# A change to a kernel

A Trainium2 kernel in raw Bass. Each change is traced through the code before it is run; then its result is given, and at the end why.

## The inputs

From the reference program:

~~~python
D_MODEL = 1024
BATCH = 1
SEQ = 256
DEPTH = 2
CHUNK = 64
N_MIXERS = 3
ROPE_THETA = 500000.0
EPS = 1e-6
NEG = -1e30
SWA_HEADS = 16
SWA_KV_HEADS = 2
SWA_HEAD_DIM = 64
SWA_WINDOW = 128
SWA_WINDOW_CHUNKS = SWA_WINDOW // CHUNK
SWA_ROT_DIM = SWA_HEAD_DIM // 4
SWA_QKV_DIM = (SWA_HEADS + 2 * SWA_KV_HEADS) * SWA_HEAD_DIM
SSM_D_INNER = 2 * D_MODEL
SSM_HEAD_DIM = 64
SSM_HEADS = SSM_D_INNER // SSM_HEAD_DIM
SSM_GROUPS = 8
SSM_STATE = 128
SSM_CONV = 4
SSM_BLOCK = CHUNK
SSM_CONV_DIM = SSM_D_INNER + 2 * SSM_GROUPS * SSM_STATE
SSM_IN_DIM = SSM_D_INNER + SSM_CONV_DIM + SSM_HEADS
MLA_HEADS = 16
MLA_Q_RANK = 768
MLA_KV_RANK = 256
MLA_NOPE_DIM = 64
MLA_ROPE_DIM = 32
MLA_V_DIM = 64
MLA_Q_BLOCK = 128
MLA_DOWN_DIM = MLA_Q_RANK + MLA_KV_RANK + MLA_ROPE_DIM
D_FF = 3584
N_EXPERTS = 8
TOP_K = 2
kernel_name = 'hybrid_swa_ssd_mla_moe_trunk'
~~~

The reference program's inputs, by name, type and shape:

~~~text
x: float32 [1, 256, 1024]
positions: int32 [1, 256]
ln_mix: float32 [2, 1024]
ln_ffn: float32 [2, 1024]
ln_final: float32 [1024]
swa_w_qkv: float32 [1, 1024, 1280]
swa_b_qkv: float32 [1, 1280]
swa_sinks: float32 [1, 16]
swa_w_o: float32 [1, 1024, 1024]
ssm_w_in: float32 [1, 1024, 6176]
ssm_conv_w: float32 [1, 4, 4096]
ssm_conv_b: float32 [1, 4096]
ssm_dt_bias: float32 [1, 32]
ssm_a_log: float32 [1, 32]
ssm_d: float32 [1, 32]
ssm_norm: float32 [1, 2048]
ssm_w_out: float32 [1, 2048, 1024]
mla_w_down: float32 [0, 1024, 1056]
mla_q_norm: float32 [0, 768]
mla_kv_norm: float32 [0, 256]
mla_w_uq: float32 [0, 768, 1536]
mla_w_ukv: float32 [0, 256, 2048]
mla_w_o: float32 [0, 1024, 1024]
ffn_w_gu: float32 [1, 1024, 7168]
ffn_w_down: float32 [1, 3584, 1024]
moe_w_router: float32 [1, 1024, 8]
moe_w_gu: float32 [1, 8, 1024, 7168]
moe_w_down: float32 [1, 8, 3584, 1024]
~~~

## The kernel

This version passes the check below. Parts that the changes do not touch are left out, as marked.

~~~python
import math
from contextlib import ExitStack
import numpy as np
import concourse.bass as bass
from concourse import mybir
ALU = mybir.AluOpType
ACT = mybir.ActivationFunctionType
F32 = mybir.dt.float32
F32R = mybir.dt.float32r
I32 = mybir.dt.int32
BF16 = mybir.dt.bfloat16
AXX = mybir.AxisListType.X
AXXY = mybir.AxisListType.XY
P = 128
T = 256
TT = T // P
D = 1024
KD = D // P
# ... lines 19 to 31 left out
KI = DI // P
G, REP, N = 8, 4, 128
# ... lines 34 to 36 left out
E = 8
RING = 6
# ... lines 39 to 52 stand in the diff
    ctx = ExitStack()
    def sb(name, shape, dt=F32):
        align = ALIGN if math.prod(shape[1:]) >= ALIGN // 4 else 32
        return ctx.enter_context(nc.sbuf_tensor(name, shape, dt, align_bytes=align))
    def sem(name):
        return ctx.enter_context(nc.semaphore(name))
    with ctx:
# ... lines 60 to 86 left out
        GR0, SO0, MOE0 = Z0 + 8, Z0 + 8 + 2 * G, Z0 + 8 + 2 * G + KI // 2
# ... lines 88 to 96 left out
        decay_mov, decay_stat, after, ident_r = phase(
            decay_mov=((TT, REP, P), F32R), decay_stat=((2, 3, P), F32R), after=((P,), F32R), ident_r=((P,), F32R))
# ... lines 99 to 102 left out
        chunk_used = sem("chunk_used")
        e_loaded = [sem(f"e_loaded{r}") for r in range(ERING)]
        def loads_until(n):
            return sum(16 * len(stream[m]) for m in range(n % RING, n + 1, RING))
        def chunk(n, w):
            return tuple(v[:, n % SPLIT, 0:SLOT // w * w].rearrange("p (k n) -> p k n", n=w) for v in (w_hi, w_lo))
        h = sb("h", [P, TT, D])
        xs = sb("xs", [P, TT, D])
        ident = sb("ident", [P, P])
# ... lines 112 to 118 stand in the diff
        cwT = sb("cwT", [P, CONV, CT])
        sinks_in = sb("sinks_in", [P, HEADS])
        sinks = sb("sinks", [P, HEADS])
# ... lines 122 to 129 left out
        column = trig[:].rearrange("p a t f -> p (a t f)")
        sm = sb("sm", [P, TT, 4, HEADS])
        dts = sb("dts", [P, 12, 2 * SH])
        rt = sb("rt", [P, 16, TT * E])
        acol = dts[:, 10:12].rearrange("p a b -> p (a b)")
        root_table = sb("root_table", [P, 8])
        zeros = sb("zeros", [P, 512])
        choice = sb("choice", [P, 2, TT, E])
        by_choice = sb("by_choice", [P, 2, TT, E])
# ... lines 139 to 147 stand in the diff
            oT_hi=((PAIRS, T), F32R), bias_q1=((512,), F32), mask_pair=((2 * CH,), BF16))
        oT_lo, = phase(oT_lo=((PAIRS, T), F32R))
# ... lines 150 to 160 left out
        z, _, acc, Xdt, arg, yg_T, sq_acc, XC_last, U = phase(
# ... lines 162 to 168 left out
        m_sg, m_hh, m_hT_a, m_hT_b, xgT, sel_first, logits_T, _, xg, yg, gain_row, cmp8 = phase(
            m_sg=((3, 512), F32), m_hh=((3, 512), F32), m_hT_a=((4, 3, P), F32), m_hT_b=((3, 3, P), F32),
            xgT=((KD, CAP), F32), sel_first=((TT, P), F32), logits_T=((T,), F32), under_xg=((4224,), F32),
            xg=((D,), F32), yg=((D,), F32), gain_row=((D,), F32), cmp8=((2, TT, E * E), F32))
# ... lines 173 to 177 left out
        bank = [ctx.enter_context(nc.psum_tensor(f"bank{i}", [P, 512], F32)) for i in range(8)]
        GATE, UP, DOWN = (0, 1, 2), (3, 4, 5), (6, 7, 5)
        FIRST_AT = [(6, 0), (5, 0), (5, 1), (4, 0), (4, 1), (4, 2), (3, 0), (3, 1)]
# ... lines 181 to 195 stand in the diff
            return (m_hT_a, k // 4, k % 4) if k < 16 else (m_hT_b, (k - 16) // 3, (k - 16) % 3)
        def place_of(head):
            return (head % 2) * PAIRS + head // 2
        x0_loaded, x1_loaded, ident_ready, gains0_loaded, gains0_T = map(
            sem, ("x0_loaded", "x1_loaded", "ident_ready", "gains0_loaded", "gains0_T"))
        gains0_sb, inv_ready = sem("gains0_sb"), sem("inv_ready")
# ... lines 202 to 214 left out
        c_dt, c_nabs, c_e, c_u1, c_ln, c_ea, c_dtA, c_acol, c_z, c_zs = map(
            sem, ("c_dt", "c_nabs", "c_e", "c_u1", "c_ln", "c_ea", "c_dtA", "c_acol", "c_z", "c_zs"))
        c_dt_parts, c_dt_sb = sem("c_dt_parts"), sem("c_dt_sb")
        c_sums, c_sumsT, c_parts, c_stat, c_abx, c_exp0 = map(
            sem, ("c_sums", "c_sumsT", "c_parts", "c_stat", "c_abx", "c_exp0"))
        c_proj, c_u, c_pad, c_conv, c_xc, c_xT, c_cb, c_abc, c_xd, c_exp, c_m, c_y, c_yadd = map(
            sem, ("c_proj", "c_u", "c_pad", "c_conv", "c_xc", "c_xT", "c_cb", "c_abc", "c_xd",
# ... lines 222 to 239 stand in the diff
        block = ctx.enter_context(nc.Block())
        @block.sync
        def _(sp):
            sp.dma_start(gains0[0:16, :], ln_mix.rearrange("l (k p) -> (l k) p", p=P)).then_inc(gains0_loaded, 16)
# ... lines 244 to 264 left out
            def expert_loads(at, e, a, b):
                for c in range(a, b):
                    sp.wait_ge(chunk_used, at * LAYER_CHUNKS + (MOE0 + c - ERING + 1))
                    expert_load(e, c)
            for c in range(RING):
                sp.wait_ge(lo_ready, MOE0 + c - RING + 1)
                expert_load(0, c)
# ... lines 272 to 283 stand in the diff
            sp.wait_ge(out_stored, 16 * TT)
        @block.gpsimd
        def _(pool_e):
            pool_e.memset(ident[:], 0.0)
            pool_e.drain()
            pool_e.affine_select(out=ident[:], in_=ident[:], compare_op=ALU.not_equal, fill=1.0, base=0,
                                 pattern=[[-1, P]], channel_multiplier=1).then_inc(ident_ready, 1)
            pool_e.memset(zeros[:], 0.0).then_inc(zeros_ready, 1)
# ... lines 292 to 295 left out
            pool_e.memset(ones[:], 1.0)
# ... lines 297 to 304 stand in the diff
            pool_e.affine_select(out=tri_lt[:], in_=tri_lt[:], compare_op=ALU.is_ge, fill=0.0, base=-1,
                                 pattern=[[1, P]], channel_multiplier=-1)
            pool_e.affine_select(out=jlt[:], in_=jlt[:], compare_op=ALU.is_ge, fill=0.0, base=-1,
# ... lines 308 to 311 left out
            for dst, a in ((bias_kv, 1024), (bias_q0, 0), (bias_q1, 512)):
                pool_e.dma_start(dst, swa_b_qkv[0, a:a + dst.shape[-1]].partition_broadcast(P)).then_inc(bias_loaded, 16)
            for dst, src in ((sinks_in, swa_sinks), (dtb, ssm_dt_bias), (alog, ssm_a_log), (dsk, ssm_d)):
                pool_e.dma_start(dst[:], src[0].partition_broadcast(P)).then_inc(bc_loaded, 16)
            pool_e.dma_start(rw[:], moe_w_router[0].rearrange("(k p) e -> p k e", p=P)).then_inc(bc_loaded, 16)
# ... lines 317 to 322 stand in the diff
            for i in range(ROUNDS * E * CAP // P):
# ... lines 324 to 334 stand in the diff
                pool_e.wait_ge(c_yTsb, 2 * g + 2)
# ... lines 336 to 339 left out
            pool_e.wait_ge(rows_ready, TT)
            pool_e.wait_ge(r_slots, 1)
            for t in range(TT):
                for i in range(2):
# ... lines 344 to 362 stand in the diff
                act.dma_start(h[:, t], x[0, t * P:(t + 1) * P]).then_inc(loaded, 16)
            for a, src in ((0, ln_ffn), (16, ssm_norm), (32, ssm_conv_b)):
                rows = src.rearrange("l (k p) -> (l k) p", p=P)
                act.dma_start(vecs[a:a + rows.shape[0], :], rows).then_inc(vec_loaded, 16)
# ... lines 367 to 597 left out
            act.wait_ge(r_max, 1)
            act.activation(rt[:, 2], rt[:, 1], ACT.Exp).then_inc(r_exp, 1)
            for k in range(KD):
                act.wait_ge(first_mm, FIRST_DONE[k])
# ... lines 602 to 667 stand in the diff
            act.activation(st[:, 4, 4:6], st[:, 4, 2:4], ACT.Sqrt).then_inc(sqrt_done, 1)
        @block.tensor
        def _(pe):
# ... lines 671 to 894 left out
            for k in range(KD):
                q = 32 * (k % 4)
                ins = pe.matmul(bank[6][q:q + SH, 0:T], dtw[:, k, :], hT[:, k, :], start=(k < 4), stop=(k >= 4),
                                tile_position=(0, q))
# ... lines 899 to 1057 left out
            pe.matmul(counts, ones[:], chosen[:, 1, :], start=False, stop=True).then_inc(r_cnt, 1)
            turn(2, 6)
            pe.wait_ge(sel_ready, 1)
            for k in range(KD):
                for t in range(TT):
                    ins = pe.matmul(first_rows[k], h[:, t, k * P:(k + 1) * P], sel_first[:, t, 0:CAP],
# ... lines 1064 to 1098 stand in the diff
                    ins.then_inc(chunk_used, 1)
# ... lines 1100 to 1163 stand in the diff
                dve.tensor_scalar(src[:, 2:4], src[:, 0:2], 1.0 / n, EPS, ALU.mult, ALU.add).then_inc(var, 1)
# ... lines 1165 to 1243 left out
            inv = inverse(st[:, 0], sqrt_done, 1)
# ... lines 1245 to 1357 left out
            def residual(t, n, ready):
                dve.wait_ge(*ready)
                hh = h[:, t, 512 * n:512 * (n + 1)]
# ... lines 1361 to 1485 left out
            def decay_parts():
# ... lines 1487 to 1498 left out
# ... lines 1499 to 1505 stand in the diff
                dve.tensor_tensor(decay_mov, arg[:, 2, 0:TT].unsqueeze(2).to_broadcast([P, TT, REP, P]),
                                  of_head.unsqueeze(1).unsqueeze(3).to_broadcast([P, TT, REP, P]),
# ... lines 1508 to 1575 left out
            for t in range(TT):
                dve.wait_ge(*((so_first, 1), (chunk_used, SO0 + KI // 2))[t])
                for n in range(2):
                    hh = h[:, t, 512 * n:512 * (n + 1)]
                    dve.scalar_tensor_tensor(hh, bank[2 * t + n][:], i[:, t:t + 1], hh, ALU.mult,
                                             ALU.add).then_inc(h_done, 1)
            r2 = [rt[:, i] for i in range(16)]
            r3 = [rt[:, i].rearrange("p (t e) -> p t e", t=TT) for i in range(16)]
# ... lines 1584 to 1601 left out
            inv = inverse(st[:, 3], sqrt_done, 4)
            dve.wait_ge(column_ready, 1)
            dve.wait_ge(r_cnt, 1)
            dve.scalar_tensor_tensor(rt[:, 11, 0:TT], r3[5][:, :, 0], -FAR, place[:, :, 0], ALU.mult, ALU.add)
            dve.drain()
            for t in range(TT):
# ... lines 1608 to 1633 stand in the diff
            dve.drain()
            dve.tensor_copy(slots_i[:], slots[:]).then_inc(r_slots, 1)
            dve.wait_ge(ffn_gain_loaded, 16)
# ... lines 1637 to 1706 stand in the diff
            i = root(4, D, st[:, 4], var_done, sqrt_done, 1, 5)
            dve.wait_ge(gain_loaded, 16)
# ... lines 1709 to 1727 left out
~~~

## The check

Each version is built for the chip and then run in the instruction-level simulator with its race detector on. The run must end, and the outputs must be finite and agree with the reference within bounds. A version can fail by a data race, a semaphore race, a deadlock, NaN or inf, wrong values, a read of memory that it has not written, or a refusal by the build. The simulator fills memory that was never written with NaN and refuses most reads of bytes that still belong to an earlier tile.

## Change 1, to the kernel above

~~~diff
--- before.py
+++ after.py
@@ -39,14 +39,19 @@
 SPLIT = 3
 FAR = 4096.0
 SLOT = 2048
+QUAD = 32
 CAP = 96
+SMALL = 64
 ROUNDS = -(-T // CAP)
-QUAD = 32
+RANK_AT = (0, 5, 1, 2, 6, 3, 4, 7)
+LARGE = 5
+GROUPS = tuple(CAP // QUAD if r < LARGE else SMALL // QUAD for r in RANK_AT)
+ROUND_ROWS = E * CAP
 BLOCKS = 4
 SETS = ((0, 512), (4 * 512, 384))
 ERING = 12
 LAYER_CHUNKS = 48
-CLEARED = ROUNDS * E * CAP // P + (ROUNDS - 1) * E + 1
+CLEARED = 2 * (ROUNDS * E * CAP // P + 1)
 def build(nc, x, positions, ln_mix, ln_ffn, ln_final, swa_w_qkv, swa_b_qkv, swa_sinks, swa_w_o,
           ssm_w_in, ssm_conv_w, ssm_conv_b, ssm_dt_bias, ssm_a_log, ssm_d, ssm_norm, ssm_w_out,
           ffn_w_gu, ffn_w_down, moe_w_router, moe_w_gu, moe_w_down, out):
@@ -112,7 +117,6 @@
         tri = sb("tri", [P, P])
         tri_lt = sb("tri_lt", [P, P])
         ones = sb("ones", [P, P])
-        first_slot = sb("first_slot", [P, TT, E])
         jlt = sb("jlt", [P, E, E])
         invf = sb("invf", [P, NF])
         vT = sb("vT", [P, P])
@@ -139,9 +143,15 @@
         gates = sb("gates", [P, 2, TT])
         slots = sb("slots", [P, 2, TT])
         slots_i = sb("slots_i", [P, 2, TT], I32)
-        last_i = sb("last_i", [P, 1], I32)
-        xg_rows = nc.dram_tensor("xg_rows", (ROUNDS * E, CAP, D), F32).ap()
-        y_rows = nc.dram_tensor("y_rows", (ROUNDS * E, CAP, D), F32).ap()
+        rounds_i = sb("rounds_i", [P, 1], I32)
+        order_i = sb("order_i", [P, E + 1], I32)
+        rank_at = sb("rank_at", [P, E])
+        base_at = sb("base_at", [P, E])
+        number = sb("number", [P, E])
+        slot_at = sb("slot_at", [P, E])
+        key_bias = sb("key_bias", [P, E])
+        rk = sb("rk", [P, 12, E])
+        xg_rows = nc.dram_tensor("xg_rows", (ROUNDS * E + 1, CAP, D), F32).ap()
         qkv, kd, qT, kT, vmid, prob, pT, oT_hi, bias_q1, mask_pair = phase(
             qkv=((TT, QKV), F32), kd=((TT, KV, 2, HD), F32), qT=((PAIRS, T), F32), kT=((KV, T), F32),
             vmid=((KV * HD,), F32), prob=((TT, HEADS, P), F32), pT=((HEADS, P), F32),
@@ -181,15 +191,27 @@
         FIRST_DONE = (1, 2, 2, 3, 3, 3, 4, 4)
         first_rows = [bank[b][:, P * a:P * a + CAP] for b, a in FIRST_AT]
         logits_T = logits_T[0:96 + E]
-        sel_last = cmp8[:].rearrange("p a t j -> p (a t j)").rearrange("p (t s) -> p t s", t=TT)[:, :, 0:CAP]
-        sel_last_T = zeros[0:CAP, 0:T].rearrange("p (t s) -> p t s", t=TT)
+        diag_slots, diag_gates = (xs[:, 0, 512 * i:512 * (i + 1)].rearrange("p (i t n) -> p i t n", i=2, t=TT) for i in range(2))
+        all_slots, all_gates = (xs[:, 1, 512 * i:512 * (i + 1)].rearrange("p (i t n) -> p i t n", i=2, t=TT) for i in range(2))
+        shares = xs[:, 0, 0:512].rearrange("p (i t n) -> p i t n", i=2, t=TT)
+        shares_T = xs[:, 0, 512:512 + T].rearrange("p (t n) -> p t n", t=TT)
         counts, place = bank[0][:, 0:E], bank[7][:, 0:2 * E].rearrange("p (t e) -> p t e", t=TT)
         def of_part(t, q, part):
             return sm[:, t, q].rearrange("p (a x i) -> p x a i", a=2, x=2)[:, part]
         def inv_of(q):
             return st[:, q, 6:8]
-        def at_quad(i):
-            return slice(i % 4 * QUAD, (i % 4 + 1) * QUAD), i // 4, i // 3, slice(i % 3 * QUAD, (i % 3 + 1) * QUAD)
+        def at_quad(p, i):
+            n = GROUPS[p]
+            return slice(i % 4 * QUAD, (i % 4 + 1) * QUAD), i // 4, i // n, slice(i % n * QUAD, (i % n + 1) * QUAD)
+        def rows_of(p):
+            return GROUPS[p % E] * QUAD
+        def y_before(p):
+            return 2 * sum(GROUPS[:p])
+        def m_y_before(p):
+            return sum(g - 1 for g in GROUPS[:p])
+        def down_groups(p):
+            last = ((12, 13, 14, 15),) if GROUPS[p] == 3 else ((12,), (13,), (14, 15))
+            return tuple((c,) for c in range(8, 12)) + last
         def down_tiles(c):
             return (2 * c, 2) if c < 12 else (c + 12, 1)
         def hidden_tile(k):
@@ -222,18 +244,17 @@
                   "c_exp", "c_m", "c_y", "c_yadd"))
         c_gated, c_sq, c_norm, c_var, c_sqrt, c_yTsb = map(
             sem, ("c_gated", "c_sq", "c_norm", "c_var", "c_sqrt", "c_yTsb"))
-        r_logit, r_max, r_exp, r_sel, r_cnt, r_passes, r_slots = map(
-            sem, ("r_logit", "r_max", "r_exp", "r_sel", "r_cnt", "r_passes", "r_slots"))
+        r_logit, r_max, r_exp, r_sel, r_cnt, r_rounds, r_order, r_slots = map(
+            sem, ("r_logit", "r_max", "r_exp", "r_sel", "r_cnt", "r_rounds", "r_order", "r_slots"))
         rwg_ready, column_ready, so_first, raw_T, r_mm, r_sb, sel_ready, first_mm = map(
             sem, ("rwg_ready", "column_ready", "so_first", "raw_T", "r_mm", "r_sb", "sel_ready", "first_mm"))
-        last_ready, last_T, last_sb, back_mm, h_final, sq_final, y_added = map(
-            sem, ("last_ready", "last_T", "last_sb", "back_mm", "h_final", "sq_final",
-                  "y_added"))
+        shares_ready, diag_ready, spread_mm, spread_sb, back_mm, h_added, sq_final = map(
+            sem, ("shares_ready", "diag_ready", "spread_mm", "spread_sb", "back_mm", "h_added", "sq_final"))
         rows_ready, rows_sent, xg_loaded, xg_T, xg_sb = map(
             sem, ("rows_ready", "rows_sent", "xg_loaded", "xg_T", "xg_sb"))
-        m_silu, m_h, m_T, m_Tsb, m_y, y_act, y_dve, y_stored, y_got_in = map(
-            sem, ("m_silu", "m_h", "m_T", "m_Tsb", "m_y", "y_act", "y_dve", "y_stored", "y_got_in"))
-        y_free, zeros_ready, rows_cleared = map(sem, ("y_free", "zeros_ready", "rows_cleared"))
+        m_silu, m_h, m_T, m_Tsb, m_y, y_act, y_dve = map(
+            sem, ("m_silu", "m_h", "m_T", "m_Tsb", "m_y", "y_act", "y_dve"))
+        zeros_ready, rows_cleared = map(sem, ("zeros_ready", "rows_cleared"))
         out_ready, out_stored = map(sem, ("out_ready", "out_stored"))
         ffn_gain_loaded, gain_loaded = map(sem, ("ffn_gain_loaded", "gain_loaded"))
         hT_his, hT_los, o_los, f_This, c_yThi = map(sem, ("hT_his", "hT_los", "o_los", "f_This", "c_yThi"))
@@ -272,12 +293,16 @@
             for c in range(RING, ERING):
                 sp.wait_ge(chunk_used, MOE0 + (c - RING) % SPLIT - SPLIT + 1)
                 expert_load(0, c)
-            sp.wait_ge(r_passes, 1)
-            last = sp.value_load(last_i[0:1, 0:1], min_val=E - 1, max_val=ROUNDS * E - 1)
+            sp.wait_ge(r_order, 1)
+            rounds = sp.value_load(rounds_i[0:1, 0:1], min_val=1, max_val=ROUNDS)
+            last = sp.snap(rounds * E - 1, min_val=E - 1, max_val=ROUNDS * E - 1)
             with sp.Fori(0, last) as it:
-                expert_loads(it, it % E, ERING, LAYER_CHUNKS)
-                expert_loads(it + 1, (it + 1) % E, 0, ERING)
-            expert_loads(last, E - 1, ERING, LAYER_CHUNKS)
+                here = sp.value_load(order_i[0:1, bass.ds(it % E, 1)], min_val=0, max_val=E - 1)
+                expert_loads(it, here, ERING, LAYER_CHUNKS)
+                following = sp.value_load(order_i[0:1, bass.ds(it % E + 1, 1)], min_val=0, max_val=E - 1)
+                expert_loads(it + 1, following, 0, ERING)
+            final = sp.value_load(order_i[0:1, E - 1:E], min_val=0, max_val=E - 1)
+            expert_loads(last, final, ERING, LAYER_CHUNKS)
             for t in range(TT):
                 sp.wait_ge(out_ready, t + 1)
                 sp.dma_start(out[0, t * P:(t + 1) * P], xs[:, t]).then_inc(out_stored, 16)
@@ -297,8 +322,6 @@
             pool_e.memset(jlt[:], 1.0)
             for i in range(NF):
                 pool_e.memset(invf[:, i:i + 1], float(np.float32(THETA ** (-2.0 * i / ROT))))
-            pool_e.iota(first_slot[:], [[0, TT], [CAP, E]], base=0, channel_multiplier=0,
-                        allow_small_or_imprecise_dtypes=True)
             pool_e.drain()
             pool_e.affine_select(out=tri[:], in_=tri[:], compare_op=ALU.is_ge, fill=0.0, base=0,
                                  pattern=[[1, P]], channel_multiplier=-1)
@@ -317,6 +340,15 @@
             pool_e.dma_start(dtw[:], block_of(ssm_w_in[0], 0, KD, C0 + G * N, SH)).then_inc(dtw_loaded, 16)
             pool_e.wait_ge(zeros_ready, 1)
             pool_e.wait_ge(f_gate, 1)
+            pool_e.iota(base_at[:], [[CAP, E]], base=0, channel_multiplier=0, allow_small_or_imprecise_dtypes=True)
+            pool_e.iota(number[:], [[1, E]], base=0, channel_multiplier=0, allow_small_or_imprecise_dtypes=True)
+            pool_e.iota(slot_at[:], [[CAP, E]], base=0, channel_multiplier=1, allow_small_or_imprecise_dtypes=True)
+            pool_e.iota(key_bias[:], [[-1, E]], base=0, channel_multiplier=0, allow_small_or_imprecise_dtypes=True)
+            for p, rank in enumerate(RANK_AT):
+                pool_e.memset(rank_at[:, p:p + 1], float(rank))
+            pool_e.drain()
+            pool_e.memset(key_bias[:, 0:1], FAR)
+            pool_e.drain()
             pool_e.iota(column, [[1, P]], base=-int(FAR), channel_multiplier=0,
                         allow_small_or_imprecise_dtypes=True).then_inc(column_ready, 1)
             xg_flat = xg_rows.rearrange("i p d -> (i p) d")
@@ -324,11 +356,10 @@
                 for a in range(2):
                     pool_e.dma_start(xg_flat[i * P:(i + 1) * P, 512 * a:512 * (a + 1)], zeros[:]
                                      ).then_inc(rows_cleared, 16)
-            for i in range(E - 1, ROUNDS * E):
-                for a in range(2):
-                    pool_e.dma_start(y_rows[i][:, 512 * a:512 * (a + 1)], zeros[0:CAP, :]
-                                     ).then_inc(rows_cleared, 16)
-            pool_e.wait_ge(rows_cleared, 2 * CLEARED * 16)
+            for a in range(2):
+                pool_e.dma_start(xg_rows[ROUNDS * E][:, 512 * a:512 * (a + 1)], zeros[0:CAP, :]
+                                 ).then_inc(rows_cleared, 16)
+            pool_e.wait_ge(rows_cleared, CLEARED * 16)
             pool_e.wait_ge(c_pad, 1)
             pool_e.memset(sq_acc, 0.0)
             for g in range(G):
@@ -344,19 +375,6 @@
                     pool_e.indirect_dma_start(xg_rows.rearrange("i p d -> (i p) d"),
                                               bass.IndirectOffsetOnAxis(slots_i[:, i, t:t + 1], 0),
                                               xs[:, t], None).then_inc(rows_sent, 16)
-            pool_e.wait_ge(r_passes, 1)
-            last = pool_e.value_load(last_i[0:1, 0:1], min_val=E - 1, max_val=ROUNDS * E - 1)
-            pool_e.sem_inc(y_free, 1)
-            with pool_e.Fori(0, last) as it:
-                pool_e.wait_ge(y_stored, it * 16 + 16)
-                pool_e.sem_inc(y_free, 1)
-            for i in range(2):
-                if i == 1:
-                    pool_e.wait_ge(y_added, TT)
-                for t in range(TT):
-                    pool_e.indirect_dma_start(xs[:, t], None, y_rows.rearrange("i p d -> (i p) d"),
-                                              bass.IndirectOffsetOnAxis(slots_i[:, i, t:t + 1], 0)
-                                              ).then_inc(y_got_in, 16)
         @block.scalar
         def _(act):
             for t, loaded in enumerate((x0_loaded, x1_loaded)):
@@ -602,66 +620,60 @@
                 ins = act.activation(xgT[:, k], first_rows[k], ACT.Copy, scale=vT[:, 24 + k:25 + k])
                 if k % 4 == 3:
                     ins.then_inc(xg_sb, 1)
-            act.wait_ge(r_passes, 1)
-            last = act.value_load(last_i[0:1, 0:1], min_val=E - 1, max_val=ROUNDS * E - 1)
             act.sem_inc(y_act, 6)
             act.activation(root_table[:, 6:7], ones[:, 6:7], ACT.Silu)
-            def expert(it, is_last):
+            act.wait_ge(rows_ready, TT)
+            act.dma_start(gain_row, ln_final.partition_broadcast(P)).then_inc(gain_loaded, 16)
+            act.wait_ge(r_rounds, 1)
+            rounds = act.value_load(rounds_i[0:1, 0:1], min_val=1, max_val=ROUNDS)
+            def expert(it, p):
                 def gate(s, w):
-                    act.wait_ge(chunk_used, it * LAYER_CHUNKS + (MOE0 + 16 * s + 8))
+                    act.wait_ge(chunk_used, it * (E * LAYER_CHUNKS) + (MOE0 + p * LAYER_CHUNKS + 16 * s + 8))
                     if s == 1:
-                        act.wait_ge(m_h, 2 * it + 1)
-                    for b in range(3):
+                        act.wait_ge(m_h, it * (2 * E) + (2 * p + 1))
+                    for b in range(GROUPS[p]):
                         ins = act.activation(m_sg[:, b, 0:w], bank[GATE[b]][:, 0:w], ACT.Silu)
                     ins.then_inc(m_silu, 1)
                 def hidden_T(s, banks):
-                    act.wait_ge(m_T, 2 * it + s + 1)
+                    act.wait_ge(m_T, it * (2 * E) + (2 * p + s + 1))
                     n = SETS[s][1] // P
-                    for b in range(3):
+                    for b in range(GROUPS[p]):
                         ins = act.activation(m_hTs[s][:, :, b], bank[banks[b]][:, 0:n * P].rearrange("p (a n) -> p a n", a=n),
                                              ACT.Copy)
                     ins.then_inc(m_Tsb, 1)
+                rows = rows_of(p + 1)
                 gate(0, 512)
-                if not is_last:
+                if p == 0:
                     act.wait_ge(rows_sent, 16 * 2 * TT)
-                    act.dma_start(xg[0:CAP], xg_rows[it + 1]).then_inc(xg_loaded, 16)
+                act.dma_start(xg[0:rows], xg_rows[it * E + (p + 1)][0:rows]).then_inc(xg_loaded, 16)
                 hidden_T(0, UP)
                 gate(1, 384)
                 hidden_T(1, GATE)
-                if is_last:
-                    act.wait_ge(last_T, 1)
-                    act.activation(sel_last_T, bank[UP[0]][0:CAP, 0:T].rearrange("p (t s) -> p t s", t=TT), ACT.Copy
-                                   ).then_inc(last_sb, 1)
+                if p == E - 1:
                     load_roots(4)
-                else:
-                    for i in range(2):
-                        act.wait_ge(xg_T, it * 2 + (i + 1))
-                        act.activation(xgT[:, 4 * i:4 * i + 4],
-                                       bank[UP[i]][:].rearrange("p (a n) -> p a n", a=4)[:, :, 0:CAP],
-                                       ACT.Copy).then_inc(xg_sb, 1)
-                for b in range(3):
-                    if b < 2:
-                        act.wait_ge(m_y, it * 2 + (b + 1))
+                for i in range(2):
+                    act.wait_ge(xg_T, it * (2 * E) + (2 * p + i + 1))
+                    act.activation(xgT[:, 4 * i:4 * i + 4, 0:rows],
+                                   bank[UP[i]][:].rearrange("p (a n) -> p a n", a=4)[:, :, 0:rows],
+                                   ACT.Copy).then_inc(xg_sb, 1)
+                for b in range(GROUPS[p]):
+                    if b < GROUPS[p] - 1:
+                        act.wait_ge(m_y, it * m_y_before(E) + (m_y_before(p) + b + 1))
                     else:
-                        act.wait_ge(chunk_used, it * LAYER_CHUNKS + (MOE0 + LAYER_CHUNKS))
-                    if b == 0:
-                        act.wait_ge(y_free, it + 1)
+                        act.wait_ge(chunk_used, it * (E * LAYER_CHUNKS) + (MOE0 + (p + 1) * LAYER_CHUNKS))
+                    if b == 0 and p > 0:
+                        act.wait_ge(back_mm, it * (2 * TT * E) + 2 * TT * p)
                     for q in (2, 3):
-                        quad, _, d, rows = at_quad(4 * b + q)
-                        act.activation(yg[rows, d * 256:(d + 1) * 256], bank[DOWN[b]][quad, 0:256], ACT.Copy
+                        quad, _, d, at = at_quad(p, 4 * b + q)
+                        act.activation(yg[at, d * 256:(d + 1) * 256], bank[DOWN[b]][quad, 0:256], ACT.Copy
                                        ).then_inc(y_act, 1)
-                if not is_last:
-                    act.wait_ge(y_act, it * 6 + 12)
-                    act.wait_ge(y_dve, it * 6 + 12)
-                    act.dma_start(y_rows[it], yg[0:CAP]).then_inc(y_stored, 16)
-            with act.Fori(0, last) as it:
-                expert(it, False)
-            act.wait_ge(rows_ready, TT)
-            act.dma_start(gain_row, ln_final.partition_broadcast(P)).then_inc(gain_loaded, 16)
-            expert(last, True)
+            with act.Fori(0, rounds) as it:
+                for p in range(E):
+                    expert(it, p)
+                act.wait_ge(back_mm, it * (2 * TT * E) + 2 * TT * E)
             for n in range(2):
                 for t in range(TT):
-                    act.wait_ge(h_final, 2 * n + t + 1)
+                    act.wait_ge(h_added, rounds * (2 * TT * E) + (2 * n + t + 1))
                     act.activation(xs[:, t, 512 * n:512 * (n + 1)], h[:, t, 512 * n:512 * (n + 1)], ACT.Square,
                                    accum_out=rt[:, 12, 2 * n + t:2 * n + t + 1]).then_inc(sq_final, 1)
             act.wait_ge(var_done, 5)
@@ -1064,35 +1076,45 @@
                                     start=(t == 0), stop=(t == TT - 1))
                 if k in (0, 2, 5, 7):
                     ins.then_inc(first_mm, 1)
-            pe.wait_ge(r_passes, 1)
-            last = pe.value_load(last_i[0:1, 0:1], min_val=E - 1, max_val=ROUNDS * E - 1)
-            def expert(it, is_last):
+            pe.wait_ge(r_rounds, 1)
+            rounds = pe.value_load(rounds_i[0:1, 0:1], min_val=1, max_val=ROUNDS)
+            def expert(it, p):
+                groups = GROUPS[p]
                 def have_e(c):
-                    pe.wait_ge(e_loaded[c % ERING], it * (LAYER_CHUNKS // ERING * 16) + 16 * (c // ERING + 1))
+                    each = LAYER_CHUNKS // ERING * 16
+                    pe.wait_ge(e_loaded[c % ERING], it * (E * each) + (p * each + 16 * (c // ERING + 1)))
                 def rows_T():
-                    pe.wait_ge(xg_loaded, it * 16 + 16)
+                    n = rows_of(p + 1)
                     for k in range(KD):
-                        ins = pe.transpose(bank[UP[k // 4]][:, k % 4 * P:k % 4 * P + CAP], xg[0:CAP, k * P:(k + 1) * P],
-                                           ident[0:CAP, 0:CAP])
+                        ins = pe.transpose(bank[UP[k // 4]][:, k % 4 * P:k % 4 * P + n], xg[0:n, k * P:(k + 1) * P],
+                                           ident[0:n, 0:n])
                         if k % 4 == 3:
                             ins.then_inc(xg_T, 1)
-                def shares_T():
-                    pe.wait_ge(last_ready, 1)
-                    for t in range(TT):
-                        ins = pe.transpose(bank[UP[0]][0:CAP, t * P:(t + 1) * P], sel_last[:, t], ident[:])
-                    ins.then_inc(last_T, 1)
+                def rows_back(t):
+                    for n in range(2):
+                        for q in range(4):
+                            quad = slice(q * QUAD, (q + 1) * QUAD)
+                            ins = pe.matmul(bank[DOWN[n]][quad, 0:512], shares_T[0:rows_of(p - 1), t, quad],
+                                            yg[0:rows_of(p - 1), 512 * n:512 * (n + 1)], start=True, stop=True,
+                                            tile_position=(0, q * QUAD))
+                        ins.then_inc(back_mm, 1)
+                def spread():
+                    pe.wait_ge(diag_ready, it + 1)
+                    for b, diag in ((6, diag_slots), (7, diag_gates)):
+                        ins = pe.matmul(bank[b][:], ones[:], diag.rearrange("p i t n -> p (i t n)"), start=True, stop=True)
+                    ins.then_inc(spread_mm, 1)
                 def hidden_T(s, banks):
-                    pe.wait_ge(m_h, 2 * it + s + 1)
-                    for b in range(3):
+                    pe.wait_ge(m_h, it * (2 * E) + (2 * p + s + 1))
+                    for b in range(groups):
                         for a in range(SETS[s][1] // P):
                             ins = pe.transpose(bank[banks[b]][:, a * P:(a + 1) * P], m_hh[:, b, a * P:(a + 1) * P], ident[:])
                     ins.then_inc(m_T, 1)
                 def up_or_gate(c, s, banks):
                     w, k = SETS[s][1], c % 8
                     have_e(c)
-                    for b in range(3):
+                    for b in range(groups):
                         for q in range(4):
-                            quad, _, block_n, rows = at_quad(4 * b + q)
+                            quad, _, block_n, rows = at_quad(p, 4 * b + q)
                             ins = pe.matmul(bank[banks[b]][quad, 0:w], xgT[:, k, rows],
                                             e_ring[:, c % ERING, block_n * w:(block_n + 1) * w],
                                             start=(k == 0), stop=(k == KD - 1), tile_position=(0, q * QUAD))
@@ -1100,64 +1122,76 @@
                 def down(chunks):
                     for c in chunks:
                         have_e(32 + c)
-                    for b in range(3):
+                    for b in range(groups):
                         if chunks[0] == 0 and b == 2:
-                            pe.wait_ge(m_h, 2 * it + 2)
+                            pe.wait_ge(m_h, it * (2 * E) + (2 * p + 2))
                         for c in chunks:
                             k0, k_n = down_tiles(c)
                             for k in range(k0, k0 + k_n):
                                 hT_at, block_k, a = hidden_tile(k)
                                 for q in range(4):
-                                    quad, _, d, rows = at_quad(4 * b + q)
-                                    i = block_k * 3 * QUAD + rows.start
+                                    quad, _, d, rows = at_quad(p, 4 * b + q)
+                                    i = block_k * groups * QUAD + rows.start
                                     ins = pe.matmul(bank[DOWN[b]][quad, 0:256],
                                                     hT_at[:, a, i // P, i % P:i % P + QUAD],
                                                     e_ring[:, (32 + c) % ERING, (k - k0) * D + d * 256:(k - k0) * D + (d + 1) * 256],
                                                     start=(k == 0), stop=(k == KF - 1), tile_position=(0, q * QUAD))
-                            if b == 2:
+                            if b == groups - 1:
                                 ins.then_inc(chunk_used, 1)
-                        if chunks[-1] == 15 and b < 2:
+                        if chunks[-1] == 15 and b < groups - 1:
                             ins.then_inc(m_y, 1)
                 for k in range(KD):
                     if k % 4 == 0:
-                        pe.wait_ge(xg_sb, it * 2 + (k // 4 + 1))
+                        pe.wait_ge(xg_sb, it * (2 * E) + (2 * p + k // 4 + 1))
+                    if k == 3:
+                        pe.wait_ge(y_act, it * y_before(E) + (6 + y_before(p)))
+                        pe.wait_ge(y_dve, it * y_before(E) + (6 + y_before(p)))
+                    if p > 0 and k == 3:
+                        pe.wait_ge(shares_ready, it * E + p)
+                    if p > 0 and k in (3, 5):
+                        pe.wait_ge(h_added, it * (2 * TT * E) + (2 * TT * p + k - 3))
                     up_or_gate(k, 0, GATE)
-                pe.wait_ge(y_act, it * 6 + 6)
-                pe.wait_ge(y_dve, it * 6 + 6)
+                    if p > 0 and k in (3, 5):
+                        rows_back(k // 2 - 1)
                 for k in range(KD):
                     up_or_gate(8 + k, 0, UP)
-                pe.wait_ge(m_silu, 2 * it + 1)
+                pe.wait_ge(m_silu, it * (2 * E) + (2 * p + 1))
                 for k in range(KD):
                     if k == 4:
                         hidden_T(0, UP)
                     up_or_gate(16 + k, 1, GATE)
-                pe.wait_ge(m_Tsb, 2 * it + 1)
+                if p == 0:
+                    spread()
+                pe.wait_ge(m_Tsb, it * (2 * E) + (2 * p + 1))
                 for k in range(KD):
                     up_or_gate(24 + k, 1, UP)
+                if p == 0:
+                    pe.wait_ge(spread_sb, it + 1)
+                else:
+                    pe.wait_ge(h_added, it * (2 * TT * E) + (2 * TT * p + 2 * TT))
                 down((0, 1))
                 down((2,))
                 down((3,))
+                pe.wait_ge(xg_loaded, it * (16 * E) + 16 * (p + 1))
                 hidden_T(1, GATE)
-                if is_last:
-                    shares_T()
-                else:
-                    rows_T()
+                rows_T()
                 for c in range(4, 8):
                     down((c,))
-                pe.wait_ge(m_Tsb, 2 * it + 2)
-                for c in range(8, 12):
-                    down((c,))
-                down((12, 13, 14, 15))
-            with pe.Fori(0, last) as it:
-                expert(it, False)
-            expert(last, True)
-            pe.wait_ge(last_sb, 1)
-            for n in range(2):
-                pe.wait_ge(y_dve, last * 6 + (10, 12)[n])
-                pe.wait_ge(y_act, last * 6 + (8, 12)[n])
-                for t in range(TT):
-                    pe.matmul(bank[2 * n + t][:], sel_last_T[:, t], yg[0:CAP, 512 * n:512 * (n + 1)], start=True,
-                              stop=True).then_inc(back_mm, 1)
+                pe.wait_ge(m_Tsb, it * (2 * E) + (2 * p + 2))
+                for chunks in down_groups(p):
+                    down(chunks)
+            with pe.Fori(0, rounds) as it:
+                for p in range(E):
+                    expert(it, p)
+                pe.wait_ge(xg_sb, it * (2 * E) + (2 * E + 2))
+                pe.wait_ge(shares_ready, it * E + E)
+                for n in range(2):
+                    pe.wait_ge(y_dve, it * y_before(E) + (6 + y_before(E - 1) + 2 * n + 2))
+                    pe.wait_ge(y_act, it * y_before(E) + (6 + y_before(E - 1) + 2 * n + 2))
+                    for t in range(TT):
+                        pe.matmul(bank[2 * n + t][:], shares_T[0:rows_of(E - 1), t], yg[0:rows_of(E - 1), 512 * n:512 * (n + 1)],
+                                  start=True, stop=True).then_inc(back_mm, 1)
+                pe.wait_ge(h_added, it * (2 * TT * E) + (2 * TT * E + 2 * TT))
         @block.vector
         def _(dve):
             def variance(n, src, var):
@@ -1499,7 +1533,7 @@
                 dve.drain()
                 dve.tensor_copy(ident_r, ident[:])
                 dve.tensor_scalar(after, tri_lt[:], -float(2 ** 100), None, ALU.mult)
-                dve.wait_ge(rows_cleared, 2 * CLEARED * 16)
+                dve.wait_ge(rows_cleared, CLEARED * 16)
                 dve.tensor_scalar(decay_of, left, bot, top, ALU.mult, ALU.add)
                 dve.tensor_scalar(arg[:, 2, 0:TT], left[:, 0:TT], top, not_bot, ALU.mult, ALU.add)
                 dve.drain()
@@ -1608,26 +1642,58 @@
                 ins = dve.tensor_scalar(sel_first[:, t, 0:CAP], column[:, 0:CAP], rt[:, 11, t:t + 1], inv[:, t:t + 1], ALU.is_equal,
                                         ALU.mult)
             ins.then_inc(sel_ready, 1)
+            dve.wait_ge(r_cnt, 2)
+            key, rank, small, reach, reach2, over, base, step = (rk[:, i] for i in range(8))
+            rank_is = cmp8[:, 0].rearrange("p t j -> p (t j)")[:, 0:E * E].rearrange("p (e j) -> p e j", e=E)
+            based = cmp8[:, 0].rearrange("p t j -> p (t j)")[:, E * E:2 * E * E].rearrange("p (e j) -> p e j", e=E)
+            taken = cmp8[:, 1].rearrange("p t j -> p (t j)")[:, 0:E * E].rearrange("p (e j) -> p e j", e=E)
+            dve.scalar_tensor_tensor(key, counts, float(E), key_bias[:], ALU.mult, ALU.add)
             dve.tensor_reduce(rt[:, 7, 0:TT], r3[0], AXX, ALU.max)
+            dve.drain()
+            dve.tensor_tensor(rank_is, key.unsqueeze(1).to_broadcast([P, E, E]), key.unsqueeze(2).to_broadcast([P, E, E]),
+                              ALU.is_gt)
+            dve.tensor_tensor(r3[1], r3[0], rt[:, 7, 0:TT].unsqueeze(2).to_broadcast([P, TT, E]), ALU.subtract)
+            dve.drain()
+            dve.tensor_reduce(rank, rank_is, AXX, ALU.add)
+            dve.tensor_tensor(r3[1], r3[1], inv.unsqueeze(2).to_broadcast([P, TT, E]), ALU.mult).then_inc(r_max, 1)
+            dve.drain()
+            dve.tensor_scalar(small, rank, LARGE - 0.5, float(CAP - SMALL), ALU.is_gt, ALU.mult)
             for i in range(2):
                 dve.tensor_scalar(choice[:, i], r3[3], float(i), None, ALU.is_equal)
             dve.drain()
-            dve.tensor_tensor(r3[1], r3[0], rt[:, 7, 0:TT].unsqueeze(2).to_broadcast([P, TT, E]), ALU.subtract)
-            dve.wait_ge(r_cnt, 2)
-            dve.tensor_reduce(rt[:, 9, 0:1], counts, AXX, ALU.max)
-            for i, r in enumerate((6, 13)):
-                dve.tensor_scalar(r3[r], place, (i + 1) * CAP - 0.5, float((E - 1) * CAP), ALU.is_gt, ALU.mult)
-            dve.drain()
-            dve.tensor_tensor(r3[1], r3[1], inv.unsqueeze(2).to_broadcast([P, TT, E]), ALU.mult).then_inc(r_max, 1)
-            for i in range(2):
-                dve.tensor_scalar(rt[:, 9, 3 + i:4 + i], rt[:, 9, 0:1], (i + 1) * CAP + 0.5, float(E), ALU.is_gt, ALU.mult)
-            dve.tensor_tensor(r3[6], r3[6], first_slot[:], ALU.add)
-            dve.tensor_tensor(r3[13], r3[13], place, ALU.add)
-            dve.drain()
-            dve.tensor_tensor(rt[:, 9, 1:2], rt[:, 9, 3:4], rt[:, 9, 4:5], ALU.add)
-            dve.tensor_tensor(r3[6], r3[6], r3[13], ALU.add)
-            dve.drain()
-            dve.tensor_scalar(last_i[:], rt[:, 9, 1:2], float(E - 1), None, ALU.add).then_inc(r_passes, 1)
+            dve.tensor_tensor(reach, counts, small, ALU.add)
+            dve.tensor_tensor(r3[6], place, small.unsqueeze(1).to_broadcast([P, TT, E]), ALU.add)
+            dve.drain()
+            dve.tensor_tensor(reach2, reach, small, ALU.add)
+            dve.tensor_scalar(over, reach, CAP + 0.5, None, ALU.is_gt)
+            dve.drain()
+            dve.scalar_tensor_tensor(over, reach2, 2 * CAP + 0.5, over, ALU.is_gt, ALU.add)
+            dve.drain()
+            dve.tensor_reduce(rk[:, 8, 0:1], over, AXX, ALU.max)
+            dve.drain()
+            dve.tensor_scalar(rounds_i[:], rk[:, 8, 0:1], 1.0, None, ALU.add).then_inc(r_rounds, 1)
+            dve.tensor_tensor(rank_is, rank.unsqueeze(2).to_broadcast([P, E, E]), rank_at[:].unsqueeze(1).to_broadcast([P, E, E]),
+                              ALU.is_equal)
+            dve.tensor_tensor(r3[13], r3[6], small.unsqueeze(1).to_broadcast([P, TT, E]), ALU.add)
+            dve.drain()
+            dve.tensor_tensor(taken, rank_is.rearrange("p e j -> p j e"), number[:].unsqueeze(1).to_broadcast([P, E, E]),
+                              ALU.mult)
+            dve.tensor_tensor(based, rank_is, base_at[:].unsqueeze(1).to_broadcast([P, E, E]), ALU.mult)
+            dve.drain()
+            dve.tensor_reduce(rk[:, 9], taken, AXX, ALU.add)
+            dve.tensor_reduce(base, based, AXX, ALU.add)
+            dve.tensor_scalar(r2[6], r2[6], CAP - 0.5, None, ALU.is_gt)
+            dve.tensor_scalar(step, small, float(ROUND_ROWS - CAP), None, ALU.add)
+            dve.drain()
+            dve.tensor_copy(order_i[:, 0:E], rk[:, 9])
+            dve.tensor_copy(order_i[:, E:E + 1], rk[:, 9, 0:1]).then_inc(r_order, 1)
+            dve.scalar_tensor_tensor(r2[6], r2[13], 2 * CAP - 0.5, r2[6], ALU.is_gt, ALU.add)
+            dve.tensor_tensor(r3[9], place, base.unsqueeze(1).to_broadcast([P, TT, E]), ALU.add)
+            dve.drain()
+            dve.tensor_tensor(r3[6], r3[6], step.unsqueeze(1).to_broadcast([P, TT, E]), ALU.mult)
+            dve.drain()
+            dve.tensor_tensor(r3[6], r3[6], r3[9], ALU.add)
+            dve.drain()
             dve.tensor_tensor(by_choice[:], choice[:], r3[6].unsqueeze(1).to_broadcast([P, 2, TT, E]), ALU.mult)
             dve.drain()
             dve.tensor_reduce(slots[:], by_choice[:], AXX, ALU.add)
@@ -1637,70 +1703,77 @@
             for t in range(TT):
                 dve.scalar_tensor_tensor(xs[:, t], h[:, t], inv[:, t:t + 1], gain_row, ALU.mult,
                                          ALU.mult).then_inc(rows_ready, 1)
-            dve.wait_ge(r_passes, 1)
-            last = dve.value_load(last_i[0:1, 0:1], min_val=E - 1, max_val=ROUNDS * E - 1)
-            def shares():
-                dve.wait_ge(r_exp, 1)
-                dve.tensor_tensor(r2[4], r2[2], r2[5], ALU.mult)
-                dve.drain()
-                dve.tensor_reduce(rt[:, 8, 0:TT], r3[4], AXX, ALU.add)
-                dve.drain()
-                dve.reciprocal(rt[:, 8, 0:TT], rt[:, 8, 0:TT])
-                dve.tensor_tensor(by_choice[:], choice[:], r3[4].unsqueeze(1).to_broadcast([P, 2, TT, E]), ALU.mult)
-                dve.drain()
-                dve.tensor_reduce(gates[:], by_choice[:], AXX, ALU.add)
-                dve.tensor_tensor(rt[:, 13, 0:TT], r3[4][:, :, E - 1], rt[:, 8, 0:TT], ALU.mult)
-                dve.tensor_scalar(rt[:, 9, 2:3], rt[:, 9, 1:2], float(CAP), (E - 1) * CAP + FAR, ALU.mult, ALU.add)
-                dve.drain()
-                dve.tensor_tensor(gates[:], gates[:], rt[:, 8, 0:TT].unsqueeze(1).to_broadcast([P, 2, TT]), ALU.mult)
-                dve.tensor_scalar(rt[:, 14, 0:TT], r3[6][:, :, E - 1], rt[:, 9, 2:3], None, ALU.subtract)
-                dve.drain()
-                for t in range(TT):
-                    ins = dve.tensor_scalar(sel_last[:, t], column[:, 0:CAP], rt[:, 14, t:t + 1], rt[:, 13, t:t + 1],
-                                            ALU.is_equal, ALU.mult)
-                ins.then_inc(last_ready, 1)
-            def rows_added(i, t):
-                dve.wait_ge(y_got_in, 16 * TT * (i + 1))
-                dve.scalar_tensor_tensor(h[:, t], xs[:, t], gates[:, i, t:t + 1], h[:, t], ALU.mult,
-                                         ALU.add).then_inc(y_added, 1)
+            dve.wait_ge(r_exp, 1)
+            dve.tensor_tensor(r2[4], r2[2], r2[5], ALU.mult)
+            dve.drain()
+            dve.tensor_reduce(rt[:, 8, 0:TT], r3[4], AXX, ALU.add)
+            dve.drain()
+            dve.reciprocal(rt[:, 8, 0:TT], rt[:, 8, 0:TT])
+            dve.tensor_tensor(by_choice[:], choice[:], r3[4].unsqueeze(1).to_broadcast([P, 2, TT, E]), ALU.mult)
+            dve.drain()
+            dve.tensor_reduce(gates[:], by_choice[:], AXX, ALU.add)
+            dve.drain()
+            dve.tensor_tensor(gates[:], gates[:], rt[:, 8, 0:TT].unsqueeze(1).to_broadcast([P, 2, TT]), ALU.mult)
             dve.sem_inc(y_dve, 6)
-            def expert(it, is_last):
+            dve.sem_inc(h_added, 2 * TT)
+            dve.wait_ge(r_rounds, 1)
+            rounds = dve.value_load(rounds_i[0:1, 0:1], min_val=1, max_val=ROUNDS)
+            def spread(it):
+                dve.drain()
+                dve.wait_ge(rows_sent, 16 * 2 * TT)
+                for i in range(2):
+                    for t in range(TT):
+                        dve.tensor_scalar(diag_slots[:, i, t], ident[:], slots[:, i, t:t + 1], None, ALU.mult)
+                        ins = dve.tensor_scalar(diag_gates[:, i, t], ident[:], gates[:, i, t:t + 1], None, ALU.mult)
+                ins.then_inc(diag_ready, 1)
+                dve.wait_ge(spread_mm, it + 1)
+                for b, at in ((6, all_slots), (7, all_gates)):
+                    ins = dve.tensor_copy(at.rearrange("p i t n -> p (i t n)"), bank[b][:])
+                ins.then_inc(spread_sb, 1)
+                dve.tensor_scalar(slots[:], slots[:], -float(ROUND_ROWS), None, ALU.add)
+                dve.drain()
+            def shares_of(p):
+                rows = slice(0, rows_of(p))
+                dve.scalar_tensor_tensor(shares[rows], all_slots[rows], slot_at[rows, p:p + 1], all_gates[rows],
+                                         ALU.is_equal, ALU.mult)
+                dve.drain()
+                dve.tensor_tensor(shares_T[rows], shares[rows, 0], shares[rows, 1], ALU.add).then_inc(shares_ready, 1)
+            def added(it, p, n, t, b):
+                dve.wait_ge(back_mm, it * (2 * TT * E) + (2 * TT * p + b + 1))
+                hh = h[:, t, 512 * n:512 * (n + 1)]
+                dve.tensor_tensor(hh, hh, bank[(2 * n + t) if p == E - 1 else DOWN[n]][:], ALU.add).then_inc(h_added, 1)
+            def expert(it, p):
                 def hidden(s, w):
-                    dve.wait_ge(chunk_used, it * LAYER_CHUNKS + (MOE0 + 16 * s + 16))
-                    dve.wait_ge(m_silu, 2 * it + s + 1)
+                    dve.wait_ge(chunk_used, it * (E * LAYER_CHUNKS) + (MOE0 + p * LAYER_CHUNKS + 16 * s + 16))
+                    dve.wait_ge(m_silu, it * (2 * E) + (2 * p + s + 1))
                     if s == 1:
-                        dve.wait_ge(m_T, 2 * it + 1)
-                    for b in range(3):
+                        dve.wait_ge(m_T, it * (2 * E) + (2 * p + 1))
+                    for b in range(GROUPS[p]):
                         ins = dve.tensor_tensor(m_hh[:, b, 0:w], m_sg[:, b, 0:w], bank[UP[b]][:, 0:w], ALU.mult)
                     ins.then_inc(m_h, 1)
-                if is_last:
-                    shares()
-                    rows_added(0, 0)
+                if p > 0:
+                    for t in range(TT):
+                        for n in range(2):
+                            added(it, p - 1, n, t, 2 * t + n)
                 hidden(0, 512)
-                if is_last:
-                    rows_added(0, 1)
+                if p == 0:
+                    spread(it)
                 hidden(1, 384)
-                if is_last:
+                shares_of(p)
+                for b in range(GROUPS[p]):
+                    if b < GROUPS[p] - 1:
+                        dve.wait_ge(m_y, it * m_y_before(E) + (m_y_before(p) + b + 1))
+                    else:
+                        dve.wait_ge(chunk_used, it * (E * LAYER_CHUNKS) + (MOE0 + (p + 1) * LAYER_CHUNKS))
+                    for q in (0, 1):
+                        quad, _, d, rows = at_quad(p, 4 * b + q)
+                        dve.tensor_copy(yg[rows, d * 256:(d + 1) * 256], bank[DOWN[b]][quad, 0:256]).then_inc(y_dve, 1)
+            with dve.Fori(0, rounds) as it:
+                for p in range(E):
+                    expert(it, p)
+                for n in range(2):
                     for t in range(TT):
-                        rows_added(1, t)
-                for b in range(3):
-                    if b < 2:
-                        dve.wait_ge(m_y, it * 2 + (b + 1))
-                    else:
-                        dve.wait_ge(chunk_used, it * LAYER_CHUNKS + (MOE0 + LAYER_CHUNKS))
-                    if b == 0:
-                        dve.wait_ge(y_free, it + 1)
-                    for q in (0, 1):
-                        quad, _, d, rows = at_quad(4 * b + q)
-                        dve.tensor_copy(yg[rows, d * 256:(d + 1) * 256], bank[DOWN[b]][quad, 0:256]).then_inc(y_dve, 1)
-            with dve.Fori(0, last) as it:
-                expert(it, False)
-            expert(last, True)
-            for n in range(2):
-                for t in range(TT):
-                    dve.wait_ge(back_mm, 2 * n + t + 1)
-                    hh = h[:, t, 512 * n:512 * (n + 1)]
-                    dve.tensor_tensor(hh, hh, bank[2 * n + t][:], ALU.add).then_inc(h_final, 1)
+                        added(it, E - 1, n, t, 2 * n + t)
             dve.wait_ge(sq_final, 4)
             dve.tensor_tensor(st[:, 4, 0:2], rt[:, 12, 0:2], rt[:, 12, 2:4], ALU.add)
             dve.drain()
~~~

### Trace

**Step 1. The diff in order.**
- Constants: GROUPS = (3,2,3,3,2,3,3,2) from RANK_AT and LARGE; CLEARED becomes 2*(18+1) = 38.
- Buffers: `first_slot`, `last_i` and `y_rows` go. `rounds_i`, `order_i`, `rank_at`, `base_at`, `number`, `slot_at`, `key_bias` and `rk` arrive; `xg_rows` has 25 blocks.
- Views: diag, all and shares views in `xs`; `at_quad` takes p.
- Semaphores: r_rounds, r_order, shares_ready, diag_ready, spread_mm, spread_sb and h_added arrive.
- sync: expert number read from `order_i`.
- gpsimd: new iotas, one more `xg_rows` block cleared, no clears of `y_rows`, no gather.
- scalar: `gain_row` load moved, eight experts per round, xg load for every p.
- tensor: `rows_back`, `spread`, tail matmuls into banks 0-3.
- vector: ranking, slots, `spread`, `shares_of`, `added`.

**Step 2. Routing arithmetic.** `key` = 8*count - e, with FAR = 4096 for expert 0; 8*256 = 2048 is smaller, so expert 0 always has rank 0 and the prefetched `expert_load(0, c)` and `sel_first` suit position 0. Keys are distinct. `rank_is[e,j]` is key_j > key_e, so its sum over j is the rank. A small expert (rank ≥ 5) has small = 32. Place 64 gives 64+32 > 95.5, step = 672+32 = 704, slot 768+base: round 1, row 0. A large one at place 96 gives 96+672 = 768. A small place 128 gives 128+1408 = 1536. Can a small expert exceed 192? Ranks 1 to 5 share at most 512, so rank 5 holds at most 102. Rounds: count+small > 96.5 and count+2*small > 192.5 match those limits. `taken` gives the expert at each position, and `based` gives 96*position.

**Step 3. Who writes the new constants?** gpsimd writes all five before a drain, changes `key_bias[:, 0:1]`, drains again, then issues the iota that increments `column_ready`. Vector waits on `column_ready` before `sel_first`, ahead of their first use. The cmp8 views cover 0:64 and 64:128 of half 0 and 0:64 of half 1, inside 128 each. Each reuse has a `drain` between.

**Step 4. Is `place` read too late?** `r3[9]` reads bank 7 after `r_rounds` has released tensor. Tensor then writes banks 0-2 and 3-5. Bank 7 is first written in `spread`, behind `diag_ready`, which follows that read on vector with drains between. `counts` in bank 0 is last read by `reach`, drained before `r_rounds`. First rows in banks 6, 5, 4 and 3 are protected by the `xg_sb` waits at k = 0 and 4. The new tensor_tensor and scalar_tensor_tensor forms have only one PSUM input each.

**Step 5. Weight stream.** With one round, `last` = 7: positions 0..6 run in the loop, each loading the rest of `here` and twelve chunks of `order_i[it%8+1]`; entry 8 repeats entry 0. `rounds_i` is complete before `r_order`. Tensor's wait for p = 3 is 192+16*(c//12+1), matching 64 increments per ring place and expert. `chunk_used` rises 32 times in gates and ups and 16 in down, because its increment sits inside `for c in chunks` at b = groups-1. For two groups the calls (12), (13), (14,15) keep that 16. `m_y` rises once at p = 1 and twice at p = 0, equal to `m_y_before`.

**Step 6. Group indexing.** For n = 2, i runs 0..7: block i//2 is 0..3, rows i%2. Columns of `e_ring` reach 4*512 = 2048. The transposed position (block_k*groups*32+rows.start) is again 32*i, matching `m_hT`. `yg` rows 0:64 and all 1024 columns are written, so `rows_back` with K = 64 reads nothing unwritten.

**Step 7. Counts for yg and h.** y_before = 0,6,10,16,22,26,32,38, total 42. At p = 1 tensor waits y_act and y_dve ≥ 12: initial 6 plus 6. h_added starts at 4; before the adds of p-1 it is 4p. The k = 3 wait is 4p, k = 5 is 4p+2 (both adds of t = 0), down waits 4p+4. Order t outer, n inner agrees with `added(..., 2*t+n)`. Banks 6 and 7 are thus never written while vector reads them. In the tail, order n outer agrees with `2*n+t`, and y waits 6+38+2 and +4 match b = 0 giving columns 0:512 for two groups. Banks 0-3 are free: `m_Tsb` covers 0-2, `xg_sb` at 18 covers bank 3. The next round waits h_added 36.

**Step 8. Spread and shares.** Diag writes wait `rows_sent` 64, so the scatters have read `xs`. ones^T times diag places token n's slot in every partition. Tensor's down at p = 0 waits `spread_sb`, so banks 6 and 7 are read out. `shares` overwrites `diag_slots` after `spread_mm`. `shares_T` of p is written after `added` has waited for the `back_mm` of p-1. Subtracting 768 per round is exact and follows the diag reads. At round 1, diag overwrites `shares_T` only after the tail's adds waited for all 32 `back_mm`. Successive updates of `h` have the drain in `shares_of` between them.

**Step 9. Final squares over `shares_T`.** The Square for n = 1, t = 0 writes `xs[:, 0, 512:1024]`, where `shares_T` lies, waiting only h_added 32*rounds+3. The fourth tail matmul reads `shares_T[:, 1]`, and that count does not cover it. Does anything else? Scalar's loop ends each round with `act.wait_ge(back_mm, it * (2 * TT * E) + 2 * TT * E)`, all 32, the fourth included. Ordered.

**Step 10. xg and yg.** Scalar loads xg once per expert; the previous transposes were awaited through `xg_T`, so only one load is in flight. p = 7 of round 2 reads block 24, which the additional clear fills. Clears are 36+2 = 38, awaited as 38*16. Scalar's yg writes for p > 0 wait back_mm 4p; vector's follow `added`. The `gain_row` load waits `rows_ready` 2, after the last vector read of the old gain.

**Step 11. Cycles?** In expert 0 tensor waits `diag_ready`; vector reaches it after `hidden(0)` and `rows_sent`, neither needing `spread`. `hidden(1)` follows `spread_mm`. `xg_loaded` needs only `gate(0)` and the scatters. Before down at p > 0, vector's four adds precede `hidden(0)`, so no ring forms. gpsimd's removed `y_free`, `y_stored` and `y_got_in` have no waits left.

**Step 12. Remaining places.** SBUF grows by well under 1 KiB; the total cannot be formed from the printed lines. `load_roots` now runs every round and its body is left out. The loads of `order_i` at a register offset depend on the builder, about which the Trainium skill does not say.

**Step 13. Weighing.** No fault emerged. The riskiest access is the final Square over `shares_T`, closed by scalar's `back_mm` wait at the end of each round. Residual doubt lies in the dynamic loads and space. The forecast is a pass.

Verdict before the run: it passes the check (chance of passing: 82 in 100).

### Result

The version passed the check. It also gave the right result on a Trainium2 chip.

## Why change 1 passed

A near version failed with a data race:

~~~text
RaceCondition: Single-core race (core 0)
READ(gates) without proper synchronization with prior op WRITE(gates) which is DVE instruction #532, but this READ is only synchronized with DVE instructions through #531.
Prior Instruction I-12709 : DVE TensorTensor out=[dt.float32@gates_set:[[4, 128], [1, 4]]] in=[dt.float32@gates_set:[[4, 128], [1, 4]], dt.float32@rt_set+128:[[256, 128], [0, 2], [1, 2]]] op=AluOpType.mult 
[cut]
~~~

From that version to this one:

~~~diff
--- before.py
+++ after.py
@@ -1720,4 +1720,5 @@
             rounds = dve.value_load(rounds_i[0:1, 0:1], min_val=1, max_val=ROUNDS)
             def spread(it):
+                dve.drain()
                 dve.wait_ge(rows_sent, 16 * 2 * TT)
                 for i in range(2):
~~~

The value most easily read too early is `gates`. Its last write is the multiply by `rt[:, 8, 0:TT]`. `spread` at p = 0 then reads it as the scalar `gates[:, i, t:t + 1]`.

On the vector queue the lines between are semaphore increments, waits, `value_load` and the three multiplies of `hidden(0, 512)`. The waits there are on other engines' events, or in the case of `r_rounds` on an earlier vector instruction, and none confirms that the multiply has completed. `dve.drain()` at the head of `spread` does.

The near version lacks that one line. Its message says that a READ(gates) is synchronized with DVE only through #531, while #532, a TensorTensor mult with `gates` as output and `rt` as input, wrote it. That is exactly this write. The message does not print the reader; likely it is the first `diag_gates` instruction. `slots` already had a `dve.drain()` after its reduce.

The rule in the message is that program order on the engine does not complete an earlier write. The vector page agrees in that it measured stale [P,1] scalar operands in back-to-back instructions. It also says that one intervening vector op removes the effect, and four intervene before the first `diag_gates` instruction: the three multiplies and the first `diag_slots` one. So whether the near version would harm a chip is unsettled (not run).

The trace in hindsight. The forecast was right. Steps 5, 7 and 9 carried most of it: the counts, and the final Square over `shares_T` closed by scalar's `back_mm` wait. 

The trace did not close the read of `gates`. Step 8 opens with "Diag writes wait `rows_sent` 64", which covers the reuse of `xs`; the source operand `gates` and the drain at the head of `spread` are not examined.

Step 12 rested on left-out lines for `load_roots` and the space total, and left the register-offset loads of `order_i` open; the pass settles those for this version.

To carry over. When a change adds a vector read of a small statistic as a [P,1] scalar, find the last vector write of that operand and the drain or wait on its completion between the two; waits on other engines' events that do not confirm that the write has completed, or on an earlier vector instruction, do not supply it.
